# A change to a kernel

A Trainium2 kernel in raw Bass. Each change is traced through the code before it is run; then its result is given, and at the end why.

## The inputs

From the reference program:

~~~python
D_MODEL = 1024
BATCH = 1
SEQ = 512
DEPTH = 2
N_META = 16
HG_HEADS = 8
HG_KDIM = 128
HG_VDIM = 128
HG_WIDTH = HG_HEADS * HG_VDIM
HG_QK_WIDTH = HG_HEADS * HG_KDIM
CHUNK = 16
AT_HEADS = 8
AT_HEAD_DIM = 64
AT_WIDTH = AT_HEADS * 2 * AT_HEAD_DIM
MIX_WIDTH = HG_WIDTH + AT_WIDTH
Q_BLOCK = 128
ROPE_THETA = 10000.0
NORM_EPS = 1e-6
F_FLOOR = 1e-30
IN_COLS = (HG_QK_WIDTH, HG_QK_WIDTH, HG_QK_WIDTH, HG_WIDTH, HG_WIDTH,
           AT_WIDTH, AT_WIDTH, AT_WIDTH, AT_WIDTH)
IN_WIDTH = 9216
kernel_name = "hymba_hgrn2_diffattn_encoder"
_drawn_inputs = setup_inputs
def setup_inputs(seed: int = 0) -> dict:
    key = jax.random.key(seed)
    ks = jax.random.split(key, 10)
    f32 = jnp.float32
    return {
        "x": jax.random.normal(ks[0], (BATCH, SEQ, D_MODEL), f32),
        "meta_tokens": jax.random.normal(ks[1], (N_META, D_MODEL), f32),
        "norm_g": 1.0 + 0.02 * jax.random.normal(ks[2], (DEPTH, D_MODEL), f32),
        "w_in": jax.random.normal(ks[3], (DEPTH, D_MODEL, IN_WIDTH), f32) * D_MODEL ** -0.5,
        "hg_lb_logits": jax.random.normal(ks[4], (DEPTH, 2, HG_QK_WIDTH), f32),
        "hg_norm_g": 1.0 + 0.02 * jax.random.normal(ks[5], (DEPTH, HG_VDIM), f32),
        "diff_lambda": 0.1 * jax.random.normal(ks[6], (DEPTH, 4, AT_HEAD_DIM), f32),
        "diff_subln_g": 1.0 + 0.02 * jax.random.normal(ks[7], (DEPTH, 2 * AT_HEAD_DIM), f32),
        "w_out": jax.random.normal(ks[8], (DEPTH, MIX_WIDTH, D_MODEL), f32) * MIX_WIDTH ** -0.5,
        "final_norm_g": 1.0 + 0.02 * jax.random.normal(ks[9], (D_MODEL,), f32),
    }
def setup_inputs(seed=0):
    import zlib
    import numpy as np
    out = dict(_drawn_inputs(seed))
    spreads = {}
    factors = {'hg_norm_g': 4.737, 'diff_subln_g': 6.23, 'final_norm_g': 2.855}
    for name, (base, spread) in spreads.items():
        noise = np.random.default_rng([zlib.crc32(name.encode()), seed]).standard_normal(out[name].shape)
        drawn = base * np.exp(spread * noise) if base else spread * noise
        out[name] = jnp.asarray(drawn.astype(out[name].dtype))
    for name, factor in factors.items():
        out[name] = (out[name] * factor).astype(out[name].dtype)
    return out
~~~

## The kernel

This version passes the check below. Parts that the changes do not touch are left out, as marked.

~~~python
import math
from contextlib import ExitStack
import concourse.bass as bass
import numpy as np
from concourse import mybir
P = 128
DEPTH = 2
D_MODEL = 1024
N_META = 16
SEQ = 512
T = N_META + SEQ
HALF = T // 2
HG_HEADS = 8
AT_HEADS = 8
AT_HEAD_DIM = 64
HEADS = HG_HEADS + AT_HEADS
KT = D_MODEL // P
# ... lines 18 to 22 left out
N_CHUNKS = SEQ // P
LEVELS = 8
META_LEVELS = 5
# ... lines 26 to 31 stand in the diff
_at = 0
for _m in (2, 4, 8, 16, 32, 64, 128):
    TOTALS_AT[_m] = _at
    _at += T // _m
TOTALS = _at
EARLY_TILES = 4
EARLY_K = KT - 1
def layer_units():
    units = []
# ... lines 41 to 48 left out
UNITS = layer_units()
LAYER_UNITS = len(UNITS)
FIRST_UNIT = {c: next(i for i, u in enumerate(UNITS) if u[1] == c and u[0] != "outA") for c in range(HEADS)}
OUT_A_END = max(i for i, u in enumerate(UNITS) if u[0] == "outA") + 1
OUT_B = UNITS.index(("outB", HEADS, 0, HEADS - 1))
# ... lines 54 to 59 stand in the diff
TURNS = LEVELS - 1
READY = LEVELS + 1
# ... lines 62 to 66 left out
def steps_of(c):
    return HG_STEPS if c < HG_HEADS else AT_STEPS
def mix_step(c):
    return HG_STEPS - 2 if c < HG_HEADS else 3
# ... lines 71 to 86 left out
def units_after(c, s):
    first, _ = fed_units(c)
    n = pieces_per_unit(c)
    return range(first + pieces_by(c, s - 2) // n, first + pieces_by(c, s - 1) // n)
def unit_of(tile):
    return next(i for i, u in enumerate(UNITS) if u[0] == "outB" and u[2] == tile)
def short(l, what):
    return l == LAST and what in REAL_ONLY
def query_chunks(l):
    return N_CHUNKS + (l < LAST)
def before(a, full, per):
# ... lines 98 to 111 stand in the diff
        units = []
    if s == 1 and c > 0:
        units = [*units_not_followed(c - 1), *units]
# ... lines 115 to 121 stand in the diff
    f32 = mybir.dt.float32
    f32r = mybir.dt.float32r
# ... lines 124 to 127 left out
    N_RAW = 2
    N_CUT = 3
    ctx = ExitStack()
    with ctx:
        def sb(name, shape, dt=f32):
            return ctx.enter_context(nc.sbuf_tensor(name, shape, dt))
        def sem(name):
            return ctx.enter_context(nc.semaphore(name))
        h = sb("h", [P, KT, T])
        u_hi = sb("u_hi", [P, KT, T], f32r)
        u_lo = sb("u_lo", [P, KT, T], f32r)
        mix_hi = sb("mix_hi", [P, 8, T], f32r)
        mix_lo = sb("mix_lo", [P, 8, T], f32r)
        w_raw = sb("w_raw", [P, N_RAW, KT, P])
        w_hi = sb("w_hi", [P, N_CUT, KT, P], f32r)
        w_lo = sb("w_lo", [P, N_CUT, KT, P], f32r)
        masks = sb("masks", [P, LEVELS - 1, P], i32)
        ident = sb("ident", [P, P])
        ones = sb("ones", [P, P])
        cos_sin = sb("cos_sin", [P, 2, T])
        g_in = sb("g_in", [P, DEPTH, KT])
# ... lines 149 to 152 left out
        one_minus_lb = sb("one_minus_lb", [P, DEPTH, 2 * HG_HEADS])
# ... lines 154 to 156 left out
        stage = sb("stage", [P, 2, 2, T])
        gate_f = sb("gate_f", [P, 3, T])
        totals = sb("totals", [P, 2, TOTALS])
        decay = sb("decay", [P, 4, T])
        ops = sb("ops", [P, 2, 4, T])
        qk_dec = sb("qk_dec", [P, 2, 2, T])
        q_raw = qk_dec[:, 1, 0, :]
# ... lines 164 to 169 left out
        v_t = sb("v_t", [P, T])
# ... lines 171 to 180 left out
        o_sums = sb("o_sums", [P, N_CHUNKS + 1])
        o_inv = sb("o_inv", [P, N_CHUNKS + 1])
# ... lines 183 to 188 stand in the diff
        row_sum = sb("row_sum", [P, 2, 2])
        row_inv = sb("row_inv", [P, 2, 2])
        proj = [ctx.enter_context(nc.psum_tensor(f"proj{i}", [P, 2, 512], f32)) for i in range(2)]
        pair = ctx.enter_context(nc.psum_tensor("pair", [P, 2, 512], f32))
# ... lines 193 to 198 stand in the diff
        out_stored = sem("out_stored")
        ones_set = sem("ones_set")
        pads_set = sem("pads_set")
        hi_cut = sem("hi_cut")
        lo_cut = sem("lo_cut")
        unit_done = sem("unit_done")
        evacuated = [sem(f"evacuated{i}") for i in range(2)]
        stage_read = sem("stage_read")
        qk_ready = sem("qk_ready")
        k_widened = sem("k_widened")
        k_copied = sem("k_copied")
        level_done = sem("level_done")
        level_read = sem("level_read")
        meta_read = sem("meta_read")
        v_turned = sem("v_turned")
# ... lines 214 to 235 left out
        pv_done = sem("pv_done")
        pv_read = sem("pv_read")
# ... lines 238 to 245 stand in the diff
        last_done = sem("last_done")
        last_added = sem("last_added")
        k_scaled = sem("k_scaled")
        stack_hi = sem("stack_hi")
        stack_lo = sem("stack_lo")
        stacked = sem("stacked")
        lb_exp = sem("lb_exp")
# ... lines 253 to 258 stand in the diff
        def chunk(c):
            return slice(N_META + c * P, N_META + (c + 1) * P)
        def evac_count(t):
            return t // 2 + 1
# ... lines 263 to 266 left out
        def two(ap):
            return ap.rearrange("p (h n) -> p h n", h=2)
# ... lines 269 to 271 left out
        def block_totals(a, m, half):
            n = (T if m <= N_META else SEQ) // m
            skip = 1 if m == N_META else 0
            src = gate_f[:, a, 0:T] if m == 1 else \
                totals[:, a, TOTALS_AT[m] + skip:TOTALS_AT[m] + n]
            return src.rearrange("p a (b h) -> p a b h", h=2)[:, :, :, half]
        def grown(l, what, bank):
            return bank[:, 0, 0:SEQ] if short(l, what) else bank[:, :, both]
        def rows_of(l, what, x):
            return x[:, N_META:T] if short(l, what) else two(x)
        def tokens(l, what):
            return slice(N_META if short(l, what) else 0, T)
        def normed(n):
            return slice(N_META if n == DEPTH else 0, T)
# ... lines 286 to 292 left out
        def halves_of(c, first, m, cols_at, n):
            at = ops[:, c % 2, first, cols_at:cols_at + n]
            return bass.AP(tensor=at.tensor, offset=at.offset,
                           ap=[[8 * T, P], [2 * m, n // (2 * m)], [T + m, 2], [1, m]])
        def moved_halves(c, first, m):
            at = 0 if m < N_META else N_META
# ... lines 299 to 301 left out
        def facing_totals(m, first):
            at = gate_f[:, :, 0:T] if m == 1 else totals[:, :, TOTALS_AT[m]:TOTALS]
# ... lines 304 to 311 left out
        def _(sp):
            def stack_other(a):
                sp.wait_ge(stack_hi, 4 * (a + 1))
                for comp, rows in enumerate(comps):
                    sp.dma_start(k_stack[comps[1 - comp], comp, :].bitcast(f32),
                                 k_stack[rows, comp, :].bitcast(f32)).then_inc(stacked, 16)
                sp.wait_ge(stack_lo, 4 * a + 2)
# ... lines 319 to 334 stand in the diff
                if u % LAYER_UNITS in STACK_AFTER:
                    stack_other(u // LAYER_UNITS * AT_HEADS + STACK_AFTER[u % LAYER_UNITS])
            for k in range(KT):
                sp.wait_ge(out_ready, k + 1)
                sp.dma_start(out_t[k], u_out(k)).then_inc(out_stored, 16)
            sp.wait_ge(out_stored, 16 * KT)
        @block.gpsimd
        def _(pool):
            pool.memset(ones[:, :], 1.0).then_inc(ones_set, 1)
            pool.memset(eps_count[:, :], D_MODEL * NORM_EPS).then_inc(ones_set, 1)
# ... lines 345 to 347 left out
            pool.memset(score_meta[:, :], 0.0).then_inc(pads_set, 1)
# ... lines 349 to 359 stand in the diff
                    pool.wait_ge(o_scaled, n)
# ... lines 361 to 365 left out
            def cut_mixed(n):
                pool.wait_ge(mix_hi_ready, n + 1)
                ts = tokens(n // HEADS, "outA")
# ... lines 369 to 393 stand in the diff
            first_squares = [0]
            def step(ins):
                own[0] += 1
                ins.then_inc(act_step, 1)
                return own[0]
            def cut_high(u):
                act.wait_ge(raw_in[u % N_RAW], 16 * (u // N_RAW + 1))
                if u >= N_CUT:
                    act.wait_ge(unit_done, u - N_CUT + 1)
# ... lines 403 to 479 stand in the diff
                act.activation(v_meta[0:N_META, :], meta[0:N_META, 0:P], ACT.Copy).then_inc(v_ready, 1)
            def scale_output(n):
                act.wait_ge(o_inv_ready, n + 1)
                chunks = query_chunks(n // HEADS)
                for j in range(chunks):
                    rows = P if j < N_CHUNKS else N_META
                    ins = act.activation(o_rows[0:rows, j, :], o_rows[0:rows, j, :], ACT.Copy,
                                         scale=o_inv[0:rows, j:j + 1])
# ... lines 488 to 599 left out
            def round_mixed(l, c):
                n = l * HEADS + c
                if c >= HG_HEADS:
                    act.wait_ge(unit_done, l * LAYER_UNITS + OUT_A_END)
                act.wait_ge(mixed, n + 1)
                ts = tokens(l, "outA")
                act.activation(mix_hi[:, c % 8, ts], mixed_t[:, ts], ACT.Copy).then_inc(mix_hi_ready, 1)
            act.wait_ge(ones_set, 4)
# ... lines 608 to 620 stand in the diff
                    act.wait_ge(lb_max, 2)
                    act.activation(lam_sum[:, :, :], lam_sum[:, :, :], ACT.Exp).then_inc(lb_exp, 1)
                for i in range(len(HG_TILES)):
# ... lines 624 to 636 left out
                act.wait_ge(act_step, own[0])
                load_root_table()
                k = 0
                for i in range(OUT_LATE, LAYER_UNITS):
# ... lines 641 to 646 stand in the diff
                        evacuate(l, i)
                root(l + 1)
        @block.vector
        def _(dve):
            own = [0]
            def step(ins):
                own[0] += 1
                ins.then_inc(dve_step, 1)
# ... lines 655 to 662 stand in the diff
                dve.tensor_tensor(lb_work[:, 1, :], lb[:, 1, :], lb_work[:, 2, :], ALU.subtract)\
                    .then_inc(lb_max, 1)
                w = step(dve.tensor_tensor(lam_prod[:, :, :], lam_in[:, :, 0, :], lam_in[:, :, 1, :],
                                           ALU.mult))
# ... lines 667 to 672 stand in the diff
                w = step(dve.reciprocal(lb_work[:, 3, :], lb_work[:, 2, :]))
                after(w)
                step(dve.tensor_tensor(lb_work[:, 0, :], lb_work[:, 0, :], lb_work[:, 3, :], ALU.mult))
                w = step(dve.tensor_tensor(lb_work[:, 1, :], lb_work[:, 1, :], lb_work[:, 3, :], ALU.mult))
                after(w)
                w = step(dve.tensor_tensor(lb_work[:, 2, :], lb_work[:, 0, :], lb_work[:, 1, :], ALU.add))
                after(w)
                step(dve.tensor_tensor(lb[:, 0, :], lb_work[:, 0, :], lb_work[:, 0, :], ALU.subtract))
                w = step(dve.tensor_tensor(lb[:, 1, :], lb_work[:, 2, :], lb_work[:, 0, :], ALU.subtract))
                after(w)
                dve.tensor_scalar(one_minus_lb[:, :, :], lb[:, :, :], -1.0, 1.0, ALU.mult, ALU.add)\
                    .then_inc(bounds_ready, 1)
                dve.wait_ge(bounds_ready, 1)
                dve.wait_ge(lb_exp, 2)
                for l in range(DEPTH):
                    init = 0.8 - 0.6 * math.exp(-0.3 * l)
                    w = step(dve.tensor_tensor(lam[:, l:l + 1], lam_sum[:, l, 0:1], lam_sum[:, l, 1:2],
                                               ALU.subtract))
                    after(w)
                    step(dve.tensor_scalar(lam[:, l:l + 1], lam[:, l:l + 1], -1.0, -init, ALU.mult, ALU.add))
                    step(dve.tensor_scalar(g_at[:, l:l + 1], g_at[:, l:l + 1],
                                           math.sqrt(P) * (1.0 - init) * 0.5, None, ALU.mult))
# ... lines 695 to 700 stand in the diff
                    dve.wait_ge(h_sq_added, n * (KT - 2) + k - 1)
                ts = normed(n)
                dve.tensor_tensor(sq[:, ts], decay[:, 0, ts] if k == 1 else sq[:, ts], decay[:, k % 4, ts],
# ... lines 704 to 730 stand in the diff
                n = l * HEADS + c
                if what in ("outA", "outB"):
                    dve.wait_ge(unit_done, t + 1)
                    sums = rows_of(l, what, h[:, j, :])
                    dve.tensor_tensor(sums, sums, grown(l, what, proj[t % 2]), ALU.add)\
                        .then_inc(evacuated[t % 2], 1)
# ... lines 737 to 739 left out
                if what == "outC":
                    for tile in range(EARLY_TILES):
                        first = l * LAYER_UNITS + unit_of(tile)
                        dve.wait_ge(evacuated[first % 2], evac_count(first))
                        if tile < EARLY_TILES - 1:
                            dve.wait_ge(last_done, l * (EARLY_TILES - 1) + tile + 1)
                        else:
                            dve.wait_ge(unit_done, t + 1)
                        sums = rows_of(l, what, h[:, tile, :])
                        dve.tensor_tensor(sums, sums, grown(l, what, last_out(l, tile)), ALU.add)\
                            .then_inc(last_added if tile < EARLY_TILES - 1 else evacuated[t % 2], 1)
# ... lines 751 to 757 stand in the diff
                a, b = stage[:, use % 2, 0, ts], stage[:, use % 2, 1, ts]
                if what in ("zf", "zb"):
                    d = 0 if what == "zf" else 1
                    row = d * HG_HEADS + c
# ... lines 762 to 764 left out
                    dve.tensor_scalar(gate_f[:, d, :], a, F_FLOOR, None, ALU.max)\
                        .then_inc(stage_read, 1)
# ... lines 767 to 771 left out
                else:
# ... lines 773 to 780 left out
                    dve.tensor_tensor(gate_f[:, d, ts], a, b, ALU.add).then_inc(stage_read, 1)
            def stack_low(a):
                for i, stack in enumerate((q_stack, k_stack)):
                    for comp, rows in enumerate(comps):
                        dve.wait_ge(stack_hi, 4 * a + 2 * i + comp + 1)
                        low = gate_f[rows, 2, :] if i == 0 else k_low[rows, comp, :]
                        dve.tensor_tensor(low, gate_f[rows, i, :], stack[rows, comp, :].bitcast(f32),
                                           ALU.subtract).then_inc(stack_lo, 1)
            def copy_level(g, lv):
# ... lines 790 to 795 stand in the diff
                dve.wait_ge(level_done, g * LEVELS + META_LEVELS)
# ... lines 797 to 816 left out
            def start_operands(l, c):
                g = l * HG_HEADS + c
                dve.wait_ge(k_scaled, 2 * (g + 1))
                dve.tensor_tensor(k_sum, ops[:, c % 2, KF, :], ops[:, c % 2, KB, :], ALU.add)\
                    .then_inc(qk_ready, 1)
                t = l * LAYER_UNITS + FIRST_UNIT[c] + 2
                dve.wait_ge(evacuated[t % 2], evac_count(t))
                dve.wait_ge(stage_read, 3 * (l * HEADS + c) + 2)
                step(dve.tensor_tensor(ops[:, c % 2, QB, :], q_raw, gate_f[:, 1, :], ALU.mult))
                dve.tensor_tensor(ops[:, c % 2, QF, :], q_raw, gate_f[:, 0, :], ALU.mult)\
                    .then_inc(qk_ready, 1)
# ... lines 828 to 890 left out
            def gate_meta(l, c):
# ... lines 892 to 895 left out
                dve.scalar_tensor_tensor(mixed_t[:, 0:N_META], meta[:, 0:N_META], gain,
                                         gates[:, c % 2, 0:N_META], ALU.mult, ALU.mult).then_inc(mixed, 1)
# ... lines 898 to 904 stand in the diff
                elif s <= LEVELS:
# ... lines 906 to 929 left out
            def attend(l, c, s):
# ... lines 931 to 940 left out
                if comp == 0 and 1 <= i < 1 + chunks:
# ... lines 942 to 951 left out
                    after(w)
# ... lines 953 to 970 stand in the diff
                        if c == 0 and s == 1:
# ... lines 972 to 988 stand in the diff
            def piece(l, i, k):
                what, c, j, _ = UNITS[i]
                t = l * LAYER_UNITS + i
                if k == 0:
                    pe.wait_ge(lo_cut, t + 1)
                    if t >= 2:
                        pe.wait_ge(evacuated[t % 2], evac_count(t - 2))
                    if what == "outA":
                        pe.wait_ge(mix_lo_ready, l * HEADS + HG_HEADS)
# ... lines 998 to 1011 stand in the diff
            def last_piece(l, tile):
                t = l * LAYER_UNITS + OUT_C
                if tile == 0:
                    pe.wait_ge(lo_cut, t + 1)
                elif tile == 1:
                    pe.wait_ge(evacuated[t % 2], evac_count(t - 2))
                else:
                    pe.wait_ge(last_added, l * (EARLY_TILES - 1) + tile - 1)
                wh, wl = w_hi[:, t % N_CUT, tile, :], w_lo[:, t % N_CUT, tile, :]
# ... lines 1021 to 1026 left out
            def feed(l, c, s):
                first, _ = fed_units(c)
# ... lines 1029 to 1031 left out
            def sum_squares(n):
                if n == 0:
                    pe.wait_ge(ones_set, 4)
                pe.wait_ge(h_sq_added, (n + 1) * (KT - 2))
                for b, cols_out, cols_n in normed_halves(n):
                    pe.matmul(pair[:, b, cols_out], ones[:, :], sq[:, cols_n], start=True, stop=False)
                pe.wait_ge(h_sq, (n + 1) * KT)
                for b, cols_out, cols_n in normed_halves(n):
                    ins = pe.matmul(pair[:, b, cols_out], ones[:, :], decay[:, (KT - 1) % 4, cols_n],
                                    start=False, stop=True)
# ... lines 1042 to 1048 stand in the diff
                    pe.wait_ge(o_taken, l * HEADS + c)
                for j in range(N_CHUNKS):
                    pe.transpose(main[:, j * P:(j + 1) * P], v_t[:, chunk(j)], ident[:, :])
                pe.transpose(meta[0:N_META, 0:P], v_t[:, 0:N_META], ident[:, :]).then_inc(v_turned, 1)
            def level(l, g, c, lv):
                pe.wait_ge(qk_ready, g * READY + lv + 1)
                if lv >= 2:
                    pe.wait_ge(level_read, g * LEVELS + lv - 1)
# ... lines 1057 to 1140 left out
            def attend(l, c, s):
# ... lines 1142 to 1174 left out
                if comp == 1 and 1 <= i < 1 + chunks:
# ... lines 1176 to 1179 left out
                    else:
                        pe.wait_ge(pv_read, before(a, 4, AT_HEADS) + j)
                    pe.wait_ge(p_ready, chunks_before + j + 1)
                    p = qk_dec[0:rows, j % 2, 0, :]
                    for kk in range(4):
# ... lines 1185 to 1198 stand in the diff
                    for s in range(steps_of(c)):
                        (hgrn if c < HG_HEADS else attend)(l, c, s)
# ... lines 1201 to 1214 left out
                for i in range(OUT_C + 1, LAYER_UNITS):
                    for k in range(KT):
                        if i == OUT_C + 1 and k == KT // 2:
                            last_piece(l, 2)
# ... lines 1219 to 1225 stand in the diff
    group = {"q": 0, "zf": 1, "zb": 2, "v": 3, "g": 4, "aq": 5, "ak": 6, "av": 7, "ag": 8}
    for l in range(DEPTH):
        for i, (what, c, j, _) in enumerate(UNITS):
# ... lines 1229 to 1233 left out
            else:
                at = group[what] * D_MODEL + (c % HG_HEADS) * P
# ... lines 1236 to 1240 left out
def constants():
# ... lines 1242 to 1245 left out
    masks = np.stack([(level == lv) for lv in range(1, LEVELS)], axis=1).astype(np.int32)
    inv = np.float32(ROPE_THETA) ** (-np.arange(0, AT_HEAD_DIM, 2, dtype=np.float32) / np.float32(AT_HEAD_DIM))
    ang = np.arange(T, dtype=np.float32)[None, :] * inv.astype(np.float32)[:, None]
    rope = np.empty((P, 2, T), np.float32)
    row = np.arange(P)
    pair = (row % AT_HEAD_DIM) // 2
    rope[:, 0] = np.cos(ang)[pair]
    rope[:, 1] = np.sin(ang)[pair] * np.where(row % 2 == 0, -1.0, 1.0)[:, None]
    return masks, np.eye(P, dtype=np.float32), rope
# ... lines 1255 to 1261 left out
    tokens = np.concatenate([meta_tokens, x[0]], axis=0)
    masks, identity, rope = constants()
# ... lines 1264 to 1285 left out
~~~

## The check

Each version is built for the chip and then run in the instruction-level simulator with its race detector on. The run must end, and the outputs must be finite and agree with the reference within bounds. A version can fail by a data race, a semaphore race, a deadlock, NaN or inf, wrong values, a read of memory that it has not written, or a refusal by the build. The simulator fills memory that was never written with NaN and refuses most reads of bytes that still belong to an earlier tile. The race detector takes semaphore waits and drains, with what follows from them, as order. Queue order serves between TensorE's matmuls and transposes, except in the row-tile case below; on another engine it does not order a compute instruction's write after an earlier compute instruction's read, whatever the distance. It also counts as data races, when nothing orders them, two engines on one PSUM bank and 32-partition quadrant, reads included; two matmuls from different row tiles of one tiling mode into one bank and quadrant; and two Pool instructions in which different Q7 cores both read or both write the same 16 partitions, the cores being counted from each operand's start partition. A wait on an engine's compute instruction covers its earlier compute instructions. Most reads of SBUF or PSUM bytes last written under another tensor's name are refused, padding included.

## Change 1, to the kernel above

~~~diff
--- before.py
+++ after.py
@@ -26,6 +26,7 @@
 HG_TILES = ("zf", "zb", "q", "v", "g")
 AT_TILES = ("aq", "ak", "av", "ag")
 LAST = DEPTH - 1
+SCALED = ("zf", "zb", "q", "v", "g", "av", "ag")
 REAL_ONLY = ("q", "g", "aq", "ag", "outA", "outB", "outC")
 STAGE_USE = {"zf": 0, "zb": 1, "g": 2, "aq": 0, "ak": 1, "ag": 2}
 TOTALS_AT = {}
@@ -54,6 +55,7 @@
 OUT_LATE = OUT_B + EARLY_TILES
 OUT_C = OUT_LATE + 2
 TILE_ORDER = (EARLY_TILES, EARLY_TILES + 1, *range(EARLY_TILES), *range(EARLY_TILES + 2, OUT_TILES))
+CUT_AFTER = {OUT_C: range(EARLY_TILES + 2), OUT_C + 1: (EARLY_TILES + 2,), OUT_C + 2: (EARLY_TILES + 3,)}
 TURN_KEYS = LEVELS + 1
 HG_STEPS = LEVELS + 5
 KF, KB, QB, QF = range(4)
@@ -98,14 +100,27 @@
     return full * min(a, LAST * per) + (full - 1) * max(a - LAST * per, 0)
 def turned(n):
     return before(n, 2, HEADS)
+def gated_by(l, what, c):
+    at = l * (3 * HG_HEADS + AT_HEADS)
+    if what == "ag":
+        return at + 3 * HG_HEADS + c - HG_HEADS + 1
+    return at + 3 * c + STAGE_USE[what] + 1
 def units_left(c):
     return units_after(c, steps_of(c)) if c >= 0 else ()
+def units_cut(c, s):
+    if s == 0:
+        return units_after(c - 1, steps_of(c - 1) - 1) if c > 0 else ()
+    earlier = units_left(c - 1) if s == 1 else ()
+    return [*earlier, *(units_after(c, s - 1) if c < HEADS else ())]
 def units_followed(c, s):
     if c == HG_HEADS - 1:
         first = fed_units(c)[0]
         units = {TURN_KEYS: [first], TURN_KEYS + 1: [first + 1, first + 2]}.get(s, [])
-    elif not HG_HEADS < c < HEADS - 1:
-        units = [*units_after(c, s)]
+    elif c < HG_HEADS:
+        units = [*units_after(c, s - 1)] if s > 0 else []
+    elif c in (HG_HEADS, HEADS - 1):
+        units = [i for i in units_after(c, s) if UNITS[i][0] != "ag"]
+        units += [i for i in units_after(c, s - 1) if UNITS[i][0] == "ag"] if s > 0 else []
     elif s % 2 == 1:
         units = [*units_after(c, s - 2), *units_after(c, s - 1)]
     else:
@@ -115,7 +130,12 @@
     return units
 def units_not_followed(c):
     end = steps_of(c)
-    late = [i for t in (end - 2, end - 1) for i in units_after(c, t)] if HG_HEADS < c < HEADS - 1 else []
+    if c < HG_HEADS - 1:
+        late = [*units_after(c, end - 1)]
+    elif HG_HEADS < c < HEADS - 1:
+        late = [i for t in (end - 2, end - 1) for i in units_after(c, t)]
+    else:
+        late = []
     return [*late, *units_left(c)]
 def encoder_trunk(nc, x_t, w_units, norm_g, lb_logits, hg_gain, lambdas, at_gain, final_g,
                   level_masks, identity, rope, out_t):
@@ -183,6 +203,7 @@
         minus_half = sb("minus_half", [P, N_CHUNKS + 1])
         mixed_t = sb("mixed_t", [P, T])
         sq = mixed_t
+        rms_inv = sb("rms_inv", [P, T])
         eps_count = sb("eps_count", [P, 1])
         warm = sb("warm", [P, 1])
         neg_max = sb("neg_max", [P, 2, 2])
@@ -193,6 +214,7 @@
         main = ctx.enter_context(nc.psum_tensor("main", [P, 512], f32))
         meta = ctx.enter_context(nc.psum_tensor("meta", [P, 512], f32))
         consts_in = sem("consts_in")
+        tables_in = sem("tables_in")
         x_in = [sem(f"x_in{k}") for k in range(KT)]
         gain_in = sem("gain_in")
         raw_in = [sem(f"raw_in{i}") for i in range(N_RAW)]
@@ -238,8 +260,9 @@
         h_sq = sem("h_sq")
         h_sq_added = sem("h_sq_added")
         h_sq_summed = sem("h_sq_summed")
-        u_ready = sem("u_ready")
         u_hi_ready = sem("u_hi_ready")
+        gated = sem("gated")
+        tables_scaled = sem("tables_scaled")
         u_lo_ready = sem("u_lo_ready")
         out_ready = sem("out_ready")
         bounds_ready = sem("bounds_ready")
@@ -253,6 +276,17 @@
         lb_max = sem("lb_max")
         act_step = sem("act_step")
         dve_step = sem("dve_step")
+        def tile_order(l):
+            return TILE_ORDER if l > 0 else tuple(range(KT))
+        def wait_tile(eng, n, k):
+            tile = tile_order(n)[k]
+            if n == 0:
+                eng.wait_ge(x_in[tile], 16)
+            elif tile < EARLY_TILES - 1:
+                eng.wait_ge(last_added, (n - 1) * (EARLY_TILES - 1) + tile + 1)
+            else:
+                t = (n - 1) * LAYER_UNITS + (OUT_C if tile == EARLY_TILES - 1 else unit_of(tile))
+                eng.wait_ge(evacuated[t % 2], evac_count(t))
         halves = (slice(0, HALF), slice(HALF, T))
         comps = (slice(0, AT_HEAD_DIM), slice(AT_HEAD_DIM, P))
         both = slice(0, HALF)
@@ -319,16 +353,23 @@
                 for comp, rows in enumerate(comps):
                     sp.dma_start(q_stack[comps[1 - comp], comp, :].bitcast(f32), gate_f[rows, 2, :])\
                         .then_inc(stacked, 16)
-            for k in range(KT):
-                sp.dma_start(h[:, k, :], x_t[:, k, :]).then_inc(x_in[k], 16)
             sp.dma_start(g_in[:, :, :], norm_g).then_inc(gain_in, 16)
+            sp.dma_start(h[:, 0, :], x_t[:, 0, :]).then_inc(x_in[0], 16)
             for u in range(DEPTH * LAYER_UNITS):
+                if u == 1:
+                    for k in range(1, KT):
+                        sp.dma_start(h[:, k, :], x_t[:, k, :]).then_inc(x_in[k], 16)
                 if u == N_RAW:
                     for dst, src in ((ident[:, :], identity), (lb[:, :, :], lb_logits), (g_hg[:, :], hg_gain),
                                      (g_at[:, :], at_gain), (g_final[:, :], final_g),
-                                     (masks[:, :, :], level_masks), (cos_sin[:, :, :], rope),
                                      (lam_in[:, :, :, :], lambdas)):
                         sp.dma_start(dst, src).then_inc(consts_in, 16)
+                if u == N_RAW + 1:
+                    sp.dma_start(masks[:, :, :], level_masks).then_inc(consts_in, 16)
+                    sp.dma_start(cos_sin[:, :, :], rope).then_inc(tables_in, 16)
+                if u == LAYER_UNITS:
+                    sp.wait_ge(stage_read, 3 * HEADS)
+                    sp.dma_start(cos_sin[:, :, :], rope).then_inc(tables_in, 16)
                 if u >= N_RAW:
                     sp.wait_ge(lo_cut, u - N_RAW + 1)
                 sp.dma_start(w_raw[:, u % N_RAW, :, :], w_units[u]).then_inc(raw_in[u % N_RAW], 16)
@@ -349,11 +390,6 @@
             pool.memset(cols[:, 7, :], 0.0).then_inc(pads_set, 1)
             pool.memset(o_rows[:, N_CHUNKS, :], 0.0).then_inc(pads_set, 1)
             pool.memset(k_low[:, :, :].bitcast(f32), 0.0).then_inc(pads_set, 1)
-            def cut_low(u):
-                pool.wait_ge(hi_cut, u + 1)
-                pool.tensor_tensor(w_lo[:, u % N_CUT, :, :], w_raw[:, u % N_RAW, :, :],
-                                   w_hi[:, u % N_CUT, :, :].bitcast(f32), ALU.subtract)\
-                    .then_inc(lo_cut, 1)
             def invert_rms(n):
                 pool.wait_ge(sq_ready, n + 1)
                 if n > 0:
@@ -369,25 +405,13 @@
                 pool.tensor_tensor(mix_lo[:, n % 8, ts], mixed_t[:, ts],
                                    mix_hi[:, n % 8, ts].bitcast(f32), ALU.subtract)\
                     .then_inc(mix_lo_ready, 1)
-            for u in range(N_CUT):
-                cut_low(u)
             for l in range(DEPTH):
-                base = l * LAYER_UNITS
-                def follow(units):
-                    for i in units:
-                        if base + i + N_CUT < DEPTH * LAYER_UNITS:
-                            cut_low(base + i + N_CUT)
-                follow(range(len(HG_TILES)))
                 for c in range(HEADS):
                     n = l * HEADS + c
-                    for s in range(steps_of(c)):
-                        if s == mix_step(c) and c > 0:
-                            cut_mixed(n - 1)
-                        follow(units_after(c, s))
+                    if c > 0:
+                        cut_mixed(n - 1)
                     invert_rms(n)
-                    follow(units_left(c))
                 cut_mixed(l * HEADS + HEADS - 1)
-                follow(range(OUT_LATE, LAYER_UNITS))
         @block.scalar
         def _(act):
             own = [0]
@@ -403,77 +427,61 @@
                 act.activation(w_hi[:, u % N_CUT, :, :], w_raw[:, u % N_RAW, :, :], ACT.Copy)\
                     .then_inc(hi_cut, 1)
             def square_h(n, k):
-                tile = k
-                if n == 0:
-                    act.wait_ge(x_in[k], 16)
-                else:
-                    l, tile = n - 1, TILE_ORDER[k]
-                    if tile < EARLY_TILES - 1:
-                        act.wait_ge(last_added, l * (EARLY_TILES - 1) + tile + 1)
-                    else:
-                        t = l * LAYER_UNITS + (OUT_C if tile == EARLY_TILES - 1 else unit_of(tile))
-                        act.wait_ge(evacuated[t % 2], evac_count(t))
+                wait_tile(act, n, k)
                 if k >= 4:
                     act.wait_ge(h_sq_added, n * (KT - 2) + max(k - 4, 1))
-                act.activation(decay[:, k % 4, normed(n)], h[:, tile, normed(n)], ACT.Square).then_inc(h_sq, 1)
+                act.activation(decay[:, k % 4, normed(n)], h[:, tile_order(n)[k], normed(n)], ACT.Square)\
+                    .then_inc(h_sq, 1)
+            def cut_u_high(l, k):
+                tile = tile_order(l)[k]
+                if k == 0 and l > 0:
+                    act.wait_ge(unit_done, (l - 1) * LAYER_UNITS + OUT_B)
+                if k == 0 and l == 0:
+                    act.wait_ge(dve_step, 1)
+                wait_tile(act, l, k)
+                act.activation(u_hi[:, tile, :], h[:, tile, :], ACT.Copy, scale=g_in[:, l, tile:tile + 1])\
+                    .then_inc(u_hi_ready, 1)
             def root(n):
                 act.wait_ge(h_sq_summed, n + 1)
                 if n == DEPTH:
-                    act.activation(sq[:, normed(n)], pair[:, 0, 0:SEQ], ACT.Sqrt, bias=eps_count[:, :])\
+                    act.activation(rms_inv[:, normed(n)], pair[:, 0, 0:SEQ], ACT.Sqrt, bias=eps_count[:, :])\
                         .then_inc(root_ready, 1)
                 else:
-                    act.activation(two(sq[:, :]), pair[:, :, both], ACT.Sqrt, bias=eps_count[:, :])\
+                    act.activation(two(rms_inv[:, :]), pair[:, :, both], ACT.Sqrt, bias=eps_count[:, :])\
                         .then_inc(root_ready, 1)
             def load_root_table():
                 step(act.activation(warm[:, :], eps_count[:, :], ACT.Sqrt))
-            def cut_u(l):
-                for k in range(KT):
-                    act.wait_ge(u_ready, l * KT + k + 1)
-                    act.activation(u_hi[:, k, :], qk_dec[:, (k % 4) // 2, k % 2, :], ACT.Copy)\
-                        .then_inc(u_hi_ready, 1)
             def evacuate(l, i):
                 what, c, j, _ = UNITS[i]
                 t = l * LAYER_UNITS + i
-                src = grown(l, what, proj[t % 2])
-                act.wait_ge(unit_done, t + 1)
-                if what not in ("outA", "outB", "outC"):
-                    use = (l * HEADS + c) * 3 + STAGE_USE.get(what, 0)
-                    if what in HG_TILES and l * HG_HEADS + c > 0:
-                        act.wait_ge(k_scaled, 2 * (l * HG_HEADS + c))
-                    if what not in ("q", "v", "av") and use >= 2:
-                        act.wait_ge(stage_read, use - 1)
-                    a, b = (rows_of(l, what, stage[:, use % 2, x, :]) for x in range(2))
-                    done = evacuated[t % 2]
-                    if what in ("zf", "zb"):
-                        d = 0 if what == "zf" else 1
-                        row = d * HG_HEADS + c
-                        if t == 0:
-                            act.wait_ge(bounds_ready, 1)
-                        step(act.activation(a, src, ACT.Sigmoid))
-                        act.activation(b, src, ACT.Sigmoid, scale=-1.0).then_inc(done, 1)
-                        act.wait_ge(done, evac_count(t))
-                        act.activation(ops[:, c % 2, (KF, KB)[d], :], stage[:, use % 2, 1, :], ACT.Copy,
-                                       scale=one_minus_lb[:, l, row:row + 1]).then_inc(k_scaled, 1)
-                    elif what == "q":
-                        g = l * HG_HEADS + c
-                        if g > 0:
-                            act.wait_ge(level_done, (g - 1) * LEVELS + 1)
-                            act.wait_ge(qk_ready, (g - 1) * READY + 2)
-                        act.activation(rows_of(l, what, q_raw), src, ACT.Copy).then_inc(done, 1)
-                    elif what in ("v", "av"):
-                        act.activation(two(v_t[:, :]), src, ACT.Copy).then_inc(done, 1)
-                    elif what in ("g", "ag"):
-                        if what == "g":
-                            step(act.activation(a, src, ACT.Sigmoid))
-                        else:
-                            step(act.activation(a, src, ACT.Tanh, scale=0.5))
-                        act.activation(b, src, ACT.Copy).then_inc(done, 1)
-                    else:
-                        act.activation(a, src, ACT.Copy,
-                                       scale=AT_HEAD_DIM ** -0.5 if what == "aq" else 1.0)\
-                            .then_inc(done, 1)
                 if t + N_CUT < DEPTH * LAYER_UNITS:
                     cut_high(t + N_CUT)
+                use = (l * HEADS + c) * 3 + STAGE_USE.get(what, 0)
+                a, b = (stage[:, use % 2, x, tokens(l, what)] for x in range(2))
+                if what in ("aq", "ak"):
+                    act.wait_ge(unit_done, t + 1)
+                    if use >= 2:
+                        act.wait_ge(stage_read, use - 1)
+                    act.activation(rows_of(l, what, stage[:, use % 2, 0, :]), grown(l, what, proj[t % 2]), ACT.Copy,
+                                   scale=AT_HEAD_DIM ** -0.5 if what == "aq" else 1.0)\
+                        .then_inc(evacuated[t % 2], 1)
+                elif what in ("zf", "zb"):
+                    d = 0 if what == "zf" else 1
+                    row = d * HG_HEADS + c
+                    act.wait_ge(evacuated[t % 2], evac_count(t))
+                    w = step(act.activation(b, a, ACT.Sigmoid, scale=-1.0))
+                    act.activation(a, a, ACT.Sigmoid).then_inc(gated, 1)
+                    if t == 0:
+                        act.wait_ge(bounds_ready, 1)
+                    act.wait_ge(act_step, w)
+                    act.activation(ops[:, c % 2, (KF, KB)[d], :], b, ACT.Copy,
+                                   scale=one_minus_lb[:, l, row:row + 1]).then_inc(k_scaled, 1)
+                elif what in ("g", "ag"):
+                    act.wait_ge(evacuated[t % 2], evac_count(t))
+                    if what == "g":
+                        act.activation(a, b, ACT.Sigmoid).then_inc(gated, 1)
+                    else:
+                        act.activation(a, b, ACT.Tanh, scale=0.5).then_inc(gated, 1)
             def copy_v(n):
                 act.wait_ge(v_turned, n + 1)
                 step(act.activation(v_main[:, :, :], main[:, :].rearrange("p (c n) -> p c n", c=4), ACT.Copy))
@@ -608,13 +616,14 @@
             act.wait_ge(pads_set, 5)
             load_root_table()
             for k in range(KT):
+                cut_u_high(0, k)
+                if k == 0:
+                    cut_high(0)
                 square_h(0, k)
-            cut_high(0)
-            root(0)
             for u in range(1, N_CUT):
                 cut_high(u)
+            root(0)
             for l in range(DEPTH):
-                cut_u(l)
                 if l == 0:
                     act.wait_ge(lb_max, 1)
                     act.activation(lb_work[:, 0:2, :], lb_work[:, 0:2, :], ACT.Exp).then_inc(lb_exp, 1)
@@ -641,6 +650,8 @@
                     if i < OUT_C:
                         evacuate(l, i)
                     for _ in range(EARLY_TILES if i == OUT_C else 1):
+                        if l < LAST:
+                            cut_u_high(l + 1, k)
                         square_h(l + 1, k)
                         k += 1
                     if i >= OUT_C:
@@ -655,8 +666,8 @@
                 return own[0]
             def after(w):
                 dve.wait_ge(dve_step, w)
-            def prepare_lower_bounds():
-                dve.wait_ge(consts_in, 16 * 8)
+            def prepare_exponents():
+                dve.wait_ge(consts_in, 16 * 6)
                 w = step(dve.tensor_tensor(lb_work[:, 2, :], lb[:, 0, :], lb[:, 1, :], ALU.max))
                 after(w)
                 step(dve.tensor_tensor(lb_work[:, 0, :], lb[:, 0, :], lb_work[:, 2, :], ALU.subtract))
@@ -667,6 +678,7 @@
                 after(w)
                 dve.tensor_reduce(lam_sum[:, :, :].rearrange("p a b -> p (a b)"), lam_prod[:, :, :],
                                   axis=X, op=ALU.add).then_inc(lb_max, 1)
+            def prepare_lower_bounds():
                 dve.wait_ge(lb_exp, 1)
                 w = step(dve.tensor_tensor(lb_work[:, 2, :], lb_work[:, 0, :], lb_work[:, 1, :], ALU.add))
                 after(w)
@@ -695,6 +707,14 @@
                 step(dve.tensor_scalar(g_hg[:, :], g_hg[:, :], math.sqrt(P), None, ALU.mult))
                 w = step(dve.tensor_scalar(g_final[:, :], g_final[:, :], math.sqrt(D_MODEL), None, ALU.mult))
                 after(w)
+            def cut_low(u):
+                dve.wait_ge(hi_cut, u + 1)
+                dve.tensor_tensor(w_lo[:, u % N_CUT, :, :], w_raw[:, u % N_RAW, :, :],
+                                  w_hi[:, u % N_CUT, :, :].bitcast(f32), ALU.subtract).then_inc(lo_cut, 1)
+            def cut_after(l, units):
+                for i in units:
+                    if l * LAYER_UNITS + i + N_CUT < DEPTH * LAYER_UNITS:
+                        cut_low(l * LAYER_UNITS + i + N_CUT)
             def add_squares(n, k):
                 dve.wait_ge(h_sq, n * KT + k + 1)
                 if k > 1:
@@ -704,27 +724,52 @@
                                   ALU.add).then_inc(h_sq_added, 1)
             def invert_roots(n):
                 dve.wait_ge(root_ready, n + 1)
-                after(step(dve.reciprocal(sq[:, normed(n)], sq[:, normed(n)])))
-            def norm_u(l):
-                invert_roots(l)
-                for k in range(KT + 1):
-                    if k < KT:
-                        if k >= 4:
-                            dve.wait_ge(u_lo_ready, l * KT + k - 4 + 1)
-                        dve.scalar_tensor_tensor(qk_dec[:, (k % 4) // 2, k % 2, :], h[:, k, :],
-                                                 g_in[:, l, k:k + 1], sq[:, :], ALU.mult, ALU.mult)\
-                            .then_inc(u_ready, 1)
-                    if k > 0:
-                        j = k - 1
-                        dve.wait_ge(u_hi_ready, l * KT + j + 1)
-                        dve.tensor_tensor(u_lo[:, j, :], qk_dec[:, (j % 4) // 2, j % 2, :],
-                                          u_hi[:, j, :].bitcast(f32), ALU.subtract)\
-                            .then_inc(u_lo_ready, 1)
+                after(step(dve.reciprocal(rms_inv[:, normed(n)], rms_inv[:, normed(n)])))
+            def cut_u_low(l, k):
+                tile = tile_order(l)[k]
+                wait_tile(dve, l, k)
+                dve.wait_ge(u_hi_ready, l * KT + k + 1)
+                dve.scalar_tensor_tensor(u_lo[:, tile, :], h[:, tile, :], g_in[:, l, tile:tile + 1],
+                                         u_hi[:, tile, :].bitcast(f32), ALU.mult, ALU.subtract)\
+                    .then_inc(u_lo_ready, 1)
+            def scale_tables(l):
+                dve.wait_ge(tables_in, 16 * (l + 1))
+                dve.tensor_tensor(cos_sin[:, :, :], cos_sin[:, :, :],
+                                  rms_inv[:, :].unsqueeze(1).to_broadcast([P, 2, T]), ALU.mult)\
+                    .then_inc(tables_scaled, 1)
+                dve.wait_ge(tables_scaled, l + 1)
+            def evacuate(l, i):
+                what, c, _, _ = UNITS[i]
+                if what not in SCALED:
+                    return
+                t = l * LAYER_UNITS + i
+                g = l * HG_HEADS + c
+                dve.wait_ge(unit_done, t + 1)
+                use = (l * HEADS + c) * 3 + STAGE_USE.get(what, 0)
+                if what in ("zf", "zb", "g", "ag") and use >= 2:
+                    dve.wait_ge(stage_read, use - 1)
+                if what in ("zf", "zb", "g"):
+                    if 2 * g + (what == "g") > 0:
+                        dve.wait_ge(k_scaled, 2 * g + (what == "g"))
+                    dst = stage[:, use % 2, 1 if what == "g" else 0, :]
+                elif what == "ag":
+                    dst = stage[:, use % 2, 1, :]
+                elif what == "q":
+                    if g > 0:
+                        dve.wait_ge(level_done, (g - 1) * LEVELS + 1)
+                        dve.wait_ge(qk_ready, (g - 1) * READY + 2)
+                    dst = q_raw
+                else:
+                    if l * HEADS + c > 0:
+                        dve.wait_ge(v_turned, l * HEADS + c)
+                    dst = v_t[:, :]
+                dve.tensor_tensor(rows_of(l, what, dst), grown(l, what, proj[t % 2]), rows_of(l, what, rms_inv),
+                                  ALU.mult).then_inc(evacuated[t % 2], 1)
             def norm_out():
                 invert_roots(DEPTH)
                 for k in range(KT):
                     dve.scalar_tensor_tensor(u_out(k), h[:, k, N_META:T], g_final[:, k:k + 1],
-                                             sq[:, N_META:T], ALU.mult, ALU.mult).then_inc(out_ready, 1)
+                                             rms_inv[:, N_META:T], ALU.mult, ALU.mult).then_inc(out_ready, 1)
             def follow(l, i):
                 what, c, j, _ = UNITS[i]
                 t = l * LAYER_UNITS + i
@@ -751,7 +796,10 @@
                         add_squares(l + 1, TILE_ORDER.index(tile) - 1)
                     return
                 use = n * 3 + STAGE_USE[what]
-                dve.wait_ge(evacuated[t % 2], evac_count(t))
+                if what in ("aq", "ak"):
+                    dve.wait_ge(evacuated[t % 2], evac_count(t))
+                else:
+                    dve.wait_ge(gated, gated_by(l, what, c))
                 if use:
                     dve.wait_ge(stage_read, use)
                 ts = tokens(l, what)
@@ -790,6 +838,8 @@
                 dve.wait_ge(level_done, g * LEVELS + lv + 1)
                 src = pair[:, lv % 2, :].rearrange("p (c n) -> p c n", c=N_CHUNKS)
                 dve.wait_ge(level_read, g * LEVELS + lv)
+                if g == 0:
+                    dve.wait_ge(consts_in, 16 * 7)
                 mask = masks[:, lv - 1, :].unsqueeze(1).to_broadcast([P, N_CHUNKS, P])
                 dve.copy_predicated(score[:, :, :], mask, src).then_inc(level_read, 1)
             def copy_meta_levels(g):
@@ -898,7 +948,10 @@
             def hgrn(l, c, s):
                 n, g = l * HEADS + c, l * HG_HEADS + c
                 if s == 0:
-                    start_operands(l, c)
+                    if c > 0:
+                        start_operands(l, c)
+                    if c == 2:
+                        scale_tables(l)
                 elif s == 1:
                     widen_keys(g, c, 1)
                     total_pairs(1)
@@ -953,18 +1006,28 @@
                     e0, e1 = decay[r, 2 * (j % 2), :], decay[r, 2 * (j % 2) + 1, :]
                     dve.scalar_tensor_tensor(qk_dec[r, j % 2, 0, :], e1, row_inv[r, j % 2, 1:2], e0,
                                              ALU.mult, ALU.add).then_inc(p_ready, 1)
-            for k in range(1, KT - 1):
-                add_squares(0, k)
             dve.wait_ge(gain_in, 16)
+            after(step(dve.tensor_scalar(g_in[:, :, :], g_in[:, :, :], math.sqrt(D_MODEL), None, ALU.mult)))
             for k in range(KT):
-                dve.wait_ge(x_in[k], 16)
-            after(step(dve.tensor_scalar(g_in[:, :, :], g_in[:, :, :], math.sqrt(D_MODEL), None, ALU.mult)))
+                cut_u_low(0, k)
+                if k == 0:
+                    cut_low(0)
+                if 1 <= k < KT - 1:
+                    add_squares(0, k)
+            prepare_exponents()
+            for u in range(1, N_CUT):
+                cut_low(u)
             for l in range(DEPTH):
-                norm_u(l)
-                if l == 0:
-                    prepare_lower_bounds()
-                for i in range(len(HG_TILES) - 1):
-                    follow(l, i)
+                invert_roots(l)
+                for i in range(len(HG_TILES)):
+                    evacuate(l, i)
+                    cut_after(l, [i])
+                    if l == i == 0:
+                        prepare_lower_bounds()
+                    if 1 <= i <= 2:
+                        follow(l, i - 1)
+                    if i == 2:
+                        start_operands(l, 0)
                 for c in range(HEADS):
                     for s in range(steps_of(c)):
                         (hgrn if c < HG_HEADS else attend)(l, c, s)
@@ -972,17 +1035,26 @@
                             follow(l, len(HG_TILES) - 1)
                         if s == stack_step(c) + 1 and HG_HEADS <= c + 1 < HEADS:
                             stack_low(l * AT_HEADS + c + 1 - HG_HEADS)
+                        for i in [*(units_left(c - 1) if s == 0 else ()), *units_after(c, s)]:
+                            evacuate(l, i)
                         for i in units_followed(c, s):
                             follow(l, i)
+                        cut_after(l, units_cut(c, s))
                 scale_output(l * HEADS + HEADS - 1)
                 for i in units_not_followed(HEADS - 1):
                     follow(l, i)
+                cut_after(l, units_cut(HEADS, 0))
+                cut_after(l, units_cut(HEADS, 1))
                 gate_main(l, HEADS - 1)
                 gate_meta(l, HEADS - 1)
                 for i in range(OUT_LATE, LAYER_UNITS):
                     follow(l, i)
                     if i > OUT_C:
                         add_squares(l + 1, TILE_ORDER.index(UNITS[i][2]) - 1)
+                    if l < LAST:
+                        for k in CUT_AFTER.get(i, ()):
+                            cut_u_low(l + 1, k)
+                    cut_after(l, [i])
             norm_out()
         @block.tensor
         def _(pe):
@@ -998,14 +1070,16 @@
                 if i == OUT_B or (i == OUT_LATE and k == EARLY_K):
                     pe.wait_ge(mix_lo_ready, l * HEADS + HG_HEADS + k + 1)
                 last_k = (EARLY_K if OUT_B <= i < OUT_LATE else KT) - 1
+                tile = k
                 if i == 0:
+                    tile = tile_order(l)[k]
                     pe.wait_ge(u_lo_ready, l * KT + k + 1)
                 hi, lo = (mix_hi, mix_lo) if what in ("outA", "outB") else (u_hi, u_lo)
-                wh, wl = w_hi[:, t % N_CUT, k, :], w_lo[:, t % N_CUT, k, :]
+                wh, wl = w_hi[:, t % N_CUT, tile, :], w_lo[:, t % N_CUT, tile, :]
                 for w, x, p in ((wh, hi, 0), (wh, lo, 1), (wl, hi, 2)):
                     for n, cols_n in enumerate((slice(N_META, T),) if short(l, what) else halves):
                         out = proj[t % 2][:, n, 0:SEQ if short(l, what) else HALF]
-                        ins = pe.matmul(out, w, x[:, k, cols_n],
+                        ins = pe.matmul(out, w, x[:, tile, cols_n],
                                         start=(k == 0 and p == 0), stop=(k == last_k and p == 2))
                 if k == last_k:
                     ins.then_inc(unit_done, 1)
@@ -1042,7 +1116,7 @@
                 ins.then_inc(h_sq_summed, 1)
             def turn_v(l, c):
                 if l == 0 and c == 0:
-                    pe.wait_ge(consts_in, 16 * 8)
+                    pe.wait_ge(consts_in, 16 * 6)
                 t = l * LAYER_UNITS + FIRST_UNIT[c] + (3 if c < HG_HEADS else 2)
                 pe.wait_ge(evacuated[t % 2], evac_count(t))
                 if l * HEADS + c > 0:
@@ -1185,14 +1259,12 @@
                         pe.transpose(main[:, kk * P:kk * P + rows], p[:, chunk(kk)], ident[0:rows, 0:rows])
                     pe.transpose(meta[0:N_META, 0:rows], p[:, 0:N_META], ident[0:rows, 0:rows])\
                         .then_inc(p_turned, 1)
-            sum_squares(0)
             for l in range(DEPTH):
-                for k in range(KT + 1):
-                    if k < KT:
-                        piece(l, 0, k)
-                    if k > 0:
-                        piece(l, 1, k - 1)
-                for i in range(2, len(HG_TILES)):
+                for k in range(KT):
+                    piece(l, 0, k)
+                    if k == (KT - 1 if l == 0 else KT // 2):
+                        sum_squares(l)
+                for i in range(1, len(HG_TILES)):
                     for k in range(KT):
                         piece(l, i, k)
                 for c in range(HEADS):
@@ -1219,7 +1291,7 @@
                         if i == OUT_C + 1 and k == EARLY_K:
                             last_piece(l, 3)
                         piece(l, i, k)
-                sum_squares(l + 1)
+            sum_squares(DEPTH)
 def packed_weights(w_in, w_out):
     units = np.empty((DEPTH * LAYER_UNITS, P, KT, P), w_in.dtype)
     turn = np.arange(P).reshape(2, 2, 32).transpose(0, 2, 1).reshape(P)
~~~

### Trace

1. Hunks in order.
   - Constants and helpers: `SCALED`, `CUT_AFTER`, `gated_by`, `units_cut`, and new `units_followed` and `units_not_followed`.
   - Buffers and semaphores: `rms_inv` [P, T] is added; `tables_in`, `gated`, `tables_scaled` are added; `u_ready` goes. `tile_order` and `wait_tile` are added.
   - SP: `h` loads are reordered. `consts_in` now gets six DMAs at u = 2 and `masks` at u = 3. `cos_sin` goes to `tables_in` and is reloaded at u = LAYER_UNITS.
   - Pool: `cut_low` is removed.
   - ACT: `cut_u_high` is added, roots go to `rms_inv`, and `evacuate` handles fewer kinds.
   - DVE: `prepare_exponents` is split off, waiting for 16 * 6. `cut_low`, `cut_u_low`, `scale_tables`, `evacuate` and a mask wait of 16 * 7 are added.
   - PE: `tile_order` for unit 0, `sum_squares` moved, and `turn_v` waits for 16 * 6.

2. Space. `rms_inv` adds 528 * 4 = 2112 bytes per partition. Several tensors are in omitted lines, so the total cannot be formed.

3. Start-up: can it deadlock? DVE waits for `gain_in`, scales `g_in` and makes `dve_step` 1. ACT's `cut_u_high(0, 0)` waits for `dve_step` 1 and `x_in[0]`, then sets `u_hi_ready` 1. ACT's `cut_high(0)` needs `raw_in[0]` at 16, which SP issues at u = 0. DVE runs `cut_u_low(0, 0)` and `cut_low(0)`, giving `lo_cut` 1. SP at u = 2 waits for exactly that 1, and `w_raw` 2 follows.

4. Squares at start. ACT k = 4 waits for `h_sq_added` 1, k = 7 for 3. DVE's `add_squares(0, 1)` comes after `cut_u_low(0, 1)` and needs `h_sq` 2, which ACT gives at k = 1. The trips advance together. PE's `sum_squares(0)` stands after `piece(0, 0, 7)`, needing `u_lo_ready` 8 and `lo_cut` 1, both supplied. ACT's `root(0)` then runs.

5. Constants. Which increments can meet `dve.wait_ge(consts_in, 16 * 6)`? The list at `u == N_RAW` has ident, lb, g_hg, g_at, g_final and lam_in: six, 96 in all. At `u == N_RAW + 1`, that is 3, SP runs `sp.dma_start(masks[:, :, :], level_masks).then_inc(consts_in, 16)`, a seventh on the same semaphore, total 112.
   - Does anything hold the seventh until the wait at 96 has passed? SP's order is: u = 2, six DMAs, `sp.wait_ge(lo_cut, 1)`, `w_raw` 2; u = 3, masks DMA, rope DMA, and only then `sp.wait_ge(lo_cut, 2)`.
   - `lo_cut` 1 comes from DVE's `cut_low(0)` in the trip k = 0 of the loop, ahead of `prepare_exponents()`. `lo_cut` 2 comes from `cut_low(1)`, after `prepare_exponents()`. So the masks DMA is held only by the event before the wait; the event after it stands one line too late.
   - At that moment SP has not waited for `consts_in` at all. All seven DMAs can be in flight. The masks increments, with some of the six still outstanding, can bring the count to 96.

6. Does the shared SP queue close this? The Trainium skill's DMA page says completion is not FIFO per issuing engine, and that a wait on a semaphore shared by DMAs in flight can pass early because the later DMA's engine completions fill the count. Queue order therefore gives nothing here. Both `lam_in` and `lb` are read behind this wait. A shortfall of the last small load, such as `lam_in`, is just what the count cannot show. The wait can be met by different sets of increments.

7. The other two `consts_in` waits. `copy_level` waits for 112 at g = 0, the full total, so that one is exact. `turn_v` at (0, 0) waits for 96. It follows `evacuated` for unit 3, whose DVE evacuation comes after `prepare_exponents()`.

8. `tables_in`: has it the same trouble? The second rope DMA comes after `sp.wait_ge(stage_read, 3 * HEADS)` = 48, and the 48 stage reads include those of heads after c = 2, where `scale_tables(0)` waits for 16. The second increment is ordered after that wait, which closes it. The 48 belongs to layer 0's last `ag`; weight unit LAYER_UNITS is needed only near layer 0's end, so SP is not stuck.

9. Evacuation, first trips. ACT's `evacuate(0, 0)` first does `cut_high(3)`, needing `raw_in[1]` 32 and `unit_done` 1. `w_raw` 3 needs `lo_cut` 2, which DVE gives before `invert_roots(0)`. DVE then writes `stage` from `proj[0]` times `rms_inv`, `evacuated[0]` becomes 1, and ACT raises `gated`. `gated_by(0, "zf", 0)` = 1, zb 2, g 3, matching ACT's order. `prepare_lower_bounds` needs `lb_exp`, issued by ACT before its first `evacuate`. No cycle appears.

10. Legality. The DVE product takes one PSUM input, `proj`, and one SBUF input, `rms_inv`; one PSUM tensor input is allowed. Output to `stage`, `q_raw` and `v_t` is SBUF. Is `rms_inv` written before it is read? `root(0)` writes every column for n = 0, and `invert_roots` waits for `root_ready`.

11. Last trips. `CUT_AFTER` gives k = 0..5 at OUT_C, 6 and 7 after: eight cuts. ACT's `cut_u_high` for k = 0 waits for `unit_done` up to OUT_B before overwriting `u_hi`, and `u_lo` is written only after `u_hi_ready`. The two follow the same `TILE_ORDER`, which PE's unit 0 uses through `tile_order(l)`. `units_cut` shifts every list by one step and ends with `cut_after(l, units_cut(HEADS, 1))`; the order of `lo_cut` stays increasing.

12. Finding. The semaphore race of step 5 exists on the fixed instruction order and needs no rare schedule to be seen by the detector: the seventh increment is unordered with the wait for 96. It is met near the start, before any output. The values may well come out right when the DMAs happen to complete in order, so the expected report is the race itself, with stale constants only its possible consequence. The unformed space total is the smaller worry. A semaphore race is forecast.

Verdict before the run: it fails with a semaphore race (chance of passing: 10 in 100).

### Result

The version failed with a semaphore race.

~~~text
SemaphoreRace: DVE (I-3558) waits for semaphore $100 consts_in >= 96, which can be met by SP (I-63) (incremented it to 16), SP (I-64) (incremented it to 32), SP (I-65) (incremented it to 48), SP (I-66) (incremented it to 64), SP (I-67) (incremented it to 80), SP (I-68) (incremented it to 96) and also by SP (I-64) (incremented it to 32), SP (I-65) (incremented it to 48), SP (I-66) (incremented it to 64), SP (I-67) (incremented it to 80), SP (I-68) (incremented it to 96), SP (I-71) (incremented it to 112): on hardware the wait may pass after either.
~~~

## Trying a fix

Step 5 found it: I-63 to I-68 are its six loads, I-71 its `masks` load, and I-3558 DVE's wait for 96. `masks` needs its own semaphore. Separately, `evacuate` overwrites `a` after `step(...)` read it, without waiting; an `act_step` wait is put between.

~~~diff
--- before.py
+++ after.py
@@ -216,4 +216,5 @@
         consts_in = sem("consts_in")
         tables_in = sem("tables_in")
+        masks_in = sem("masks_in")
         x_in = [sem(f"x_in{k}") for k in range(KT)]
         gain_in = sem("gain_in")
@@ -366,5 +367,5 @@
                         sp.dma_start(dst, src).then_inc(consts_in, 16)
                 if u == N_RAW + 1:
-                    sp.dma_start(masks[:, :, :], level_masks).then_inc(consts_in, 16)
+                    sp.dma_start(masks[:, :, :], level_masks).then_inc(masks_in, 16)
                     sp.dma_start(cos_sin[:, :, :], rope).then_inc(tables_in, 16)
                 if u == LAYER_UNITS:
@@ -471,4 +472,5 @@
                     act.wait_ge(evacuated[t % 2], evac_count(t))
                     w = step(act.activation(b, a, ACT.Sigmoid, scale=-1.0))
+                    act.wait_ge(act_step, w)
                     act.activation(a, a, ACT.Sigmoid).then_inc(gated, 1)
                     if t == 0:
@@ -840,5 +842,5 @@
                 dve.wait_ge(level_read, g * LEVELS + lv)
                 if g == 0:
-                    dve.wait_ge(consts_in, 16 * 7)
+                    dve.wait_ge(masks_in, 16)
                 mask = masks[:, lv - 1, :].unsqueeze(1).to_broadcast([P, N_CHUNKS, P])
                 dve.copy_predicated(score[:, :, :], mask, src).then_inc(level_read, 1)
~~~

`consts_in` now totals 96, so both waits for 96 need all six loads, and `masks_in` has one load and an exact wait. The added ACT wait is for the instruction just issued, so it cannot form a cycle. One more semaphore must fit the limit. The main risk is a data race or wrong order that the first report hid in this large change, especially through left-out lines; passing is somewhat more likely than not. Chance of passing: 66 in 100.

The patched version passed the check.

The run confirms that one semaphore per group closes the race on `consts_in`; the patched version was not run on a chip. Moving `masks` cures that fault and keeps the split loading. The extra `act_step` wait is a separate hunk. The only message named `consts_in`; this wait follows the check's rule that, outside TensorE, queue order does not order a compute instruction's write after an earlier compute instruction's read: the second sigmoid overwrites the `a` that the first one reads.

## Why change 1 failed

A wait for a count is safe from an increment that it did not count when that increment is ordered after the wait, or after all the increments that it counted. The masks increment was ordered after neither. The Trainium skill's DMA page gives the reason that one queue does not help: completion is not FIFO per issuing engine.

Before the change eight DMAs fed `consts_in` and both waits asked for `16 * 8`, the full total. On a chip DVE could read `lb` or `lam_in` before it lands.

The trace in hindsight. The trace's forecast was right, by the true cause. Steps 5 and 6 decided it.

Step 7 is false where it says that `turn_v`'s wait "follows `evacuated` for unit 3": the printed code puts `pe.wait_ge(consts_in, 16 * 6)` before `pe.wait_ge(evacuated[t % 2], evac_count(t))`. PE does reach it after `prepare_exponents()`, because its pieces of unit 4 wait for the evacuation of unit 2. Its remark that the wait for 112 is exact holds.

The patched version settles the doubts of steps 2, 3, 8, 9 and 11 for this check. Space, start-up order, the `tables_in` reload and the last cuts are unchanged there, evacuation gained only one ACT wait, and the version passed. The space total rested on left-out lines.

To carry over. When a change splits a group of DMAs that share one semaphore, compare each wait with the full total: a wait for fewer needs every later increment held until that wait has passed or until the increments that it counts have landed, and issue order on the same queue does not hold it.
